# A change to a kernel

A Trainium2 kernel in raw Bass. Each change is traced through the code before it is run; then its result is given, and at the end why.

## The inputs

From the reference program:

~~~python
D_MODEL = 1024
BATCH = 1
SEQ = 512
DEPTH = 1
MEM_LEN = 256
MLA_HEADS = 8
MLA_NOPE_DIM = 64
MLA_ROPE_DIM = 32
MLA_V_DIM = 64
MLA_Q_LORA = 384
MLA_KV_LORA = 256
FOX_HEADS = 8
FOX_HEAD_DIM = 64
MEM_HEADS = 4
MEM_HEAD_DIM = 128
N_BRANCHES = 3
D_FF = 2816
BLOCK_Q = 128
ROPE_THETA = 10000.0
LN_EPS = 1e-5
RMS_EPS = 1e-6
DEEPNORM_ALPHA = (2.0 * DEPTH) ** 0.25
DEEPNORM_BETA = (8.0 * DEPTH) ** -0.25
MLA_W = MLA_HEADS * MLA_V_DIM
FOX_W = FOX_HEADS * FOX_HEAD_DIM
MEM_W = MEM_HEADS * MEM_HEAD_DIM
IN_COLS = MLA_Q_LORA + MLA_KV_LORA + MLA_ROPE_DIM + 3 * FOX_W + FOX_HEADS + MEM_W + N_BRANCHES * D_MODEL
kernel_name = "hybrid_mla_fox_memxattn_macaron_deepnorm"
_drawn_inputs = setup_inputs
def setup_inputs(seed: int = 0) -> dict:
    key = jax.random.key(seed)
    ks = jax.random.split(key, 32)
    L = DEPTH
    def nrm(k, shape, scale):
        return jax.random.normal(k, shape, jnp.float32) * scale
    x = nrm(ks[0], (BATCH, SEQ, D_MODEL), 1.0)
    mem = nrm(ks[1], (BATCH, MEM_LEN, D_MODEL), 1.0)
    start = jax.random.randint(ks[2], (BATCH, 1), 0, 1024, dtype=jnp.int32)
    positions = (start + jnp.arange(SEQ, dtype=jnp.int32)[None, :]).astype(jnp.int32)
    return {
        "x": x,
        "mem": mem,
        "positions": positions,
        "ln1_g": 1.0 + nrm(ks[3], (L, D_MODEL), 0.02),
        "ln1_b": nrm(ks[4], (L, D_MODEL), 0.02),
        "ffn1_w_in": nrm(ks[5], (L, D_MODEL, 2 * D_FF), D_MODEL ** -0.5),
        "ffn1_w_down": nrm(ks[6], (L, D_FF, D_MODEL), D_FF ** -0.5 * DEEPNORM_BETA),
        "w_in": nrm(ks[7], (L, D_MODEL, IN_COLS), D_MODEL ** -0.5),
        "b_gate": nrm(ks[8], (L, N_BRANCHES * D_MODEL), 0.01),
        "mla_q_norm": 1.0 + nrm(ks[9], (L, MLA_Q_LORA), 0.02),
        "mla_w_uq": nrm(ks[10], (L, MLA_Q_LORA, MLA_HEADS * (MLA_NOPE_DIM + MLA_ROPE_DIM)), MLA_Q_LORA ** -0.5),
        "mla_kv_norm": 1.0 + nrm(ks[11], (L, MLA_KV_LORA), 0.02),
        "mla_w_ukv": nrm(ks[12], (L, MLA_KV_LORA, MLA_HEADS * (MLA_NOPE_DIM + MLA_V_DIM)), MLA_KV_LORA ** -0.5),
        "fox_b_f": 2.0 + nrm(ks[13], (L, FOX_HEADS), 0.5),
        "mem_w_kv": nrm(ks[14], (L, D_MODEL, 2 * MEM_W), D_MODEL ** -0.5),
        "w_br_mla": nrm(ks[15], (L, MLA_W, D_MODEL), MLA_W ** -0.5),
        "w_br_fox": nrm(ks[16], (L, FOX_W, D_MODEL), FOX_W ** -0.5),
        "w_br_mem": nrm(ks[17], (L, MEM_W, D_MODEL), MEM_W ** -0.5),
        "w_out": nrm(ks[18], (L, D_MODEL, D_MODEL), D_MODEL ** -0.5 * DEEPNORM_BETA),
        "ln2_g": 1.0 + nrm(ks[19], (L, D_MODEL), 0.02),
        "ln2_b": nrm(ks[20], (L, D_MODEL), 0.02),
        "ffn2_w_in": nrm(ks[21], (L, D_MODEL, 2 * D_FF), D_MODEL ** -0.5),
        "ffn2_w_down": nrm(ks[22], (L, D_FF, D_MODEL), D_FF ** -0.5 * DEEPNORM_BETA),
        "ln3_g": 1.0 + nrm(ks[23], (L, D_MODEL), 0.02),
        "ln3_b": nrm(ks[24], (L, D_MODEL), 0.02),
    }
def setup_inputs(seed=0):
    import zlib
    import numpy as np
    out = dict(_drawn_inputs(seed))
    spreads = {}
    factors = {'ln1_g': 2.942,
     'b_gate': 34.779,
     'mla_q_norm': 8.0,
     'mla_kv_norm': 8.0,
     'fox_b_f': 3.046,
     'ln2_g': 2.806,
     'ln2_b': 2.919,
     'ln3_g': 8.443,
     'ln3_b': 8.278}
    for name, (base, spread) in spreads.items():
        noise = np.random.default_rng([zlib.crc32(name.encode()), seed]).standard_normal(out[name].shape)
        drawn = base * np.exp(spread * noise) if base else spread * noise
        out[name] = __import__('jax').numpy.asarray(drawn.astype(out[name].dtype))
    for name, factor in factors.items():
        out[name] = (out[name] * factor).astype(out[name].dtype)
    return out
~~~

## The kernel

This version passes the check below. Parts that the changes do not touch are left out, as marked.

~~~python
from contextlib import ExitStack
import numpy as np
import concourse.bass as bass
from concourse import mybir
F32 = mybir.dt.float32
F32R = mybir.dt.float32r
I32 = mybir.dt.int32
ALU = mybir.AluOpType
ACT = mybir.ActivationFunctionType
AX = mybir.AxisListType
P = 128
S, D, M = 512, 1024, 256
KD = D // P
NT = S // P
FF = 2816
NF = FF // P
HEADS, MEM_HEADS = 8, 4
NOPE, ROPE, DV = 64, 32, 64
QK_MLA = NOPE + ROPE
QL, KVL = 384, 256
KQ, KKV = QL // P, KVL // P
FOX_W = 512
ALPHA = 2.0 ** 0.25
# ... lines 24 to 33 left out
RING = 4
# ... lines 35 to 37 left out
B_MV = B_MK + 4
B_C = B_MV + 4
B_KF = B_C + KQ + KKV
# ... lines 41 to 46 left out
B_MG = B_FV2 + 2
# ... lines 48 to 50 left out
B_END = B_DN2 + NF
E_MK, E_MV, E_C, E_KF, E_MQ, E_FQK, E_UQ, E_K, E_V, E_FV, E_ALL = 0, 4, 6, 11, 13, 17, 25, 33, 41, 45, 49
J_MEM, J_MLA, J_FOX, J_END = 0, 4, 12, 20
# ... lines 54 to 56 left out
def shape_constants():
    c = np.zeros((P, 8), np.float32)
    half = ROPE // 2
# ... lines 60 to 68 left out
def layer_program(nc, x, mem, positions, ln1_g, ln1_b, ffn1_w_in, ffn1_w_down, w_in, b_gate,
                  mla_q_norm, mla_w_uq, mla_kv_norm, mla_w_ukv, fox_b_f, mem_w_kv, w_br_mla, w_br_fox,
                  w_br_mem, w_out, ln2_g, ln2_b, ffn2_w_in, ffn2_w_down, ln3_g, ln3_b, consts, out):
    with ExitStack() as ctx:
# ... lines 73 to 87 left out
        X = at("X", [P, NT, D], F32, 80 * K1)
        merged = at("merged", [P, KD, S], F32, 80 * K1)
        A = 96 * K1
# ... lines 91 to 93 left out
        Q = at("Q", [P, HEADS, S], F32, A)
        craw = at("craw", [P, KQ + KKV, S], F32, A)
# ... lines 96 to 98 left out
        cqhi = at("cqhi", [P, KQ, S], F32R, A + 20 * K1)
        cqlo = at("cqlo", [P, KQ, S], F32R, A + 26 * K1)
        V = at("V", [P, NT, 512], F32, A + 32 * K1)
        mv = at("mv", [P, 2, 512], F32, A + 32 * K1)
        rms = at("rms", [P, 2, S], F32, A + 36 * K1)
# ... lines 104 to 107 left out
        ckhi = at("ckhi", [P, KKV, S], F32R, A + 56 * K1)
        cklo = at("cklo", [P, KKV, S], F32R, A + 60 * K1)
# ... lines 110 to 116 left out
        T = PB + 5 * K1
        pthi = at("pthi", [P, 1024], F32R, T)
        ptlo = at("ptlo", [P, 1024], F32R, T + 4 * K1)
        res = at("res", [P, 2, D], F32, T)
        tabs = at("tabs", [P, 5, S], F32, 80 * K1)
        rtmp = at("rtmp", [P, S], F32, 90 * K1)
        G = T + 8 * K1
# ... lines 124 to 128 left out
        lng = at("lng", [P, D], F32, G)
        lnb = at("lnb", [P, D], F32, G + 4 * K1)
# ... lines 131 to 139 left out
        SM = Z + 3584
# ... lines 141 to 143 left out
        gq, bf = rms_gain[:, 0:KQ + KKV], rms_gain[:, 5:6]
        moments = at("moments", [P, 16], F32, SM + 160)
        stats = moments[:, 0:12].rearrange("p (a b) -> p a b", b=6)
        mvar, rstd = moments[:, 12:14], moments[:, 14:16]
# ... lines 148 to 151 left out
        ps = ctx.enter_context(nc.psum_tensor("ps", [P, 8, 512], F32))
        spill = nc.dram_tensor("spill_x1", (S, D), F32, kind="Internal").ap()
        def sem(name):
            return ctx.enter_context(nc.semaphore(name))
        w_raw = [sem(f"w_raw{i}") for i in range(RING)]
        w_hi, w_lo = sem("w_hi"), sem("w_lo")
        w_used = sem("w_used")
# ... lines 159 to 163 left out
        sp_out = sem("sp_out")
        f_rows = sem("f_rows")
        y_out = sem("y_out")
        pool_c = sem("pool_c")
        act_c = sem("act_c")
        t_done = sem("t_done")
        t_hi, t_lo = sem("t_hi"), sem("t_lo")
# ... lines 171 to 176 stand in the diff
        pj = sem("pj")
        sq_done, ss_done = sem("sq_done"), sem("ss_done")
        rm_sd, rm_r = sem("rm_sd"), sem("rm_r")
        cn, cn_hi, cn_lo = sem("cn"), sem("cn_hi"), sem("cn_lo")
        tb_v, tb_s = sem("tb_v"), sem("tb_s")
        fg_v, fg_s = sem("fg_v"), sem("fg_s")
        rp = sem("rp")
# ... lines 184 to 196 left out
        def wait(eng, s, v):
            if not isinstance(v, int) or v > 0:
                eng.wait_ge(s, v)
        def apart(eng, *held):
            if any(not isinstance(v, int) for v in held):
# ... lines 202 to 223 left out
        def before(br, i, p):
# ... lines 225 to 229 left out
            n, like, _ = block(B_MG + 16 * br + 2 * p - 2, i)
# ... lines 231 to 238 left out
        def _(sp):
            def load(b, src):
                n, like, lap = b
                apart(sp, n)
                wait(sp, w_lo, n - RING + 1)
# ... lines 244 to 246 left out
                sp.dma_start(dst, src).then_inc(w_raw[like % RING], 16)
# ... lines 248 to 269 left out
            sp.dma_start(cst[:], consts).then_inc(c_in, 16)
            first = up(B_UP1, ffn1_w_in)
            for t in range(2):
                sp.dma_start(X[:, t, :], xv[t]).then_inc(x_in[t], 16)
            load(block(B_UP1), kcols(ffn1_w_in, 0))
            for t in range(2, NT):
                sp.dma_start(X[:, t, :], xv[t]).then_inc(x_in[t], 16)
# ... lines 277 to 279 left out
            sp.dma_start(res[:, :, :], memv).then_inc(m_in, 16)
            with nc.allow_non_contiguous_dma(reason="small per-feature parameters"):
                sp.dma_start(bg[:], b_gate.rearrange("(c p) -> p c", p=P)).then_inc(k_in, 16)
                sp.dma_start(gq[:, 0:KQ], mla_q_norm.rearrange("(c p) -> p c", p=P)).then_inc(k_in, 16)
                sp.dma_start(gq[:, KQ:KQ + KKV], mla_kv_norm.rearrange("(c p) -> p c", p=P)).then_inc(k_in, 16)
                sp.dma_start(bf[0:HEADS, :], fox_b_f.rearrange("(p a) -> p a", a=1)).then_inc(k_in, 16)
            sp.dma_start(pos[64:96, :], positions.partition_broadcast(ROPE)).then_inc(k_in, 16)
# ... lines 287 to 299 left out
            for t in range(NT):
                wait(sp, lnc, 6 * (t + 1))
                sp.dma_start(spill[t * P:(t + 1) * P, :], X[:, t, :]).then_inc(sp_out, 16)
# ... lines 303 to 306 left out
            n, like, lap = block(B_KF)
            wait(sp, w_lo, n - RING + 1)
            kfv = raw[:, n % RING, :].rearrange("p (k m) -> p k m", m=P)
            sp.dma_start(kfv[:, :, 64:96], kcols(w_in, C_KPE, ROPE)).then_inc(w_raw[n % RING], 16)
            with nc.allow_non_contiguous_dma(reason="eight columns"):
                sp.dma_start(kfv[:, :, 96:104], kcols(w_in, C_FLOG, HEADS)).then_inc(kf_in, 16)
# ... lines 313 to 325 left out
            wait(sp, fg_v, 7)
            wait(sp, rp, 12)
            for r0, s0 in ((64, 1), (65, 2), (66, 0), (67, 0), (96, 0), (97, 0), (98, 3), (99, 4)):
                sp.dma_start(Kt[r0:r0 + 1, :, :], tabs[0:HEADS, s0, :]).then_inc(f_rows, 16)
            for b, (w_br, gate) in enumerate(((w_br_mem, 2), (w_br_mla, 0), (w_br_fox, 1))):
# ... lines 331 to 335 left out
            wait(sp, ms_lo, KD)
            wait(sp, sp_out, 16 * NT)
            for t in range(NT):
                sp.dma_start(X[:, t, :], spill[t * P:(t + 1) * P, :]).then_inc(x_in[t], 16)
# ... lines 340 to 345 left out
            wait(sp, lnc, 6 * 2 * NT)
            ln_params(ln3_g, ln3_b)
            with sp.Fori(2, NF // 2) as i:
                second(i)
            dn2 = down(B_DN2, ffn2_w_down)
            with sp.Fori(0, NF // 4) as i:
# ... lines 352 to 361 stand in the diff
            nc.gpsimd.memset(maskF[:], 0.0).then_inc(pool_c, 1)
            nc.gpsimd.memset(ones[:], 1.0).then_inc(pool_c, 1)
            pool.wait_ge(pool_c, 3)
            nc.gpsimd.affine_select(out=ident[:], in_=ident[:], compare_op=ALU.not_equal, fill=1.0, base=0,
                                    pattern=[[-1, P]], channel_multiplier=1).then_inc(pool_c, 1)
            nc.gpsimd.affine_select(out=maskF[:], in_=maskF[:], compare_op=ALU.is_ge, fill=NEG, base=0,
                                    pattern=[[-1, P]], channel_multiplier=1).then_inc(pool_c, 1)
            def low(b):
                n, like, lap = b
                v = wcols(like)
                pool.wait_ge(w_hi, n + 1)
                nc.gpsimd.tensor_tensor(v(wlo), v(raw), v(whi).bitcast(F32), ALU.subtract).then_inc(w_lo, 1)
# ... lines 374 to 381 left out
                for j in range(RING):
                    low(block(B_MG + 3 + j, i))
            for n in range(B_MG + 47, B_OUT + 3):
                low(block(n))
            with pool.Fori(0, (B_END - B_OUT - 3) // RING) as i:
                for j in range(RING):
# ... lines 388 to 393 stand in the diff
                n, like, lap = b
                v = wcols(like)
                act.wait_ge(w_raw[like % RING], lap * 16 + 16)
                if like == B_KF:
                    act.wait_ge(kf_in, 16)
                wait(act, w_used, n - RING + 1)
# ... lines 400 to 405 left out
            def sd(q):
                act.wait_ge(lnc, 6 * q + 3)
                nc.scalar.activation(rstd[:, q % 2:q % 2 + 1], mvar[:, 1:2], ACT.Sqrt,
                                     bias=cst[:, 2:3]).then_inc(ln_sd, 1)
            def up(b0, h0):
                def body(i):
                    for p in range(2):
                        na, la, _ = block(b0 + 2 * p, i)
                        f = i * 2 + p
                        act.wait_ge(w_used, na + 1)
                        wait(act, h_done, f + h0 - 1)
# ... lines 417 to 420 left out
            def hidden_hi(f, slot, h0, after=None):
                apart(act, f)
                act.wait_ge(h_done, f + h0 + 1)
                if after is not None:
                    act.wait_ge(w_used, after)
                nc.scalar.activation(hhi[:, slot, :], row(h, f), ACT.Copy).then_inc(hs_hi, 1)
            def ffn(b0, b1, h0, start):
# ... lines 428 to 433 left out
                with act.Fori(0, 4) as i:
                    for j in range(RING):
                        n, _, _ = block(b1 + j, i)
# ... lines 437 to 441 left out
            def evac(dst, src, done_sem, done, **kw):
                act.wait_ge(done_sem, done)
                nc.scalar.activation(dst, src, ACT.Identity if kw else ACT.Copy, **kw).then_inc(ev, 1)
# ... lines 445 to 539 left out
            def head(kind, J, hd, pair, p, more, nxt, a, b, after=lambda qt: None):
                j = J(0)
                src = v_source(kind, hd)
                apart(act, j)
                wait(act, pv_done, j)
                nc.scalar.activation(v_parts(kind)[0], src, ACT.Copy).then_inc(sv_hi, 1)
                def probs_hi(kb):
                    w = S if kind == "mem" else S - P * kb
                    off = PT_OFF[kind != "mem"][kb]
                    act.wait_ge(pt_done, pt_first(j) + kb + 1)
                    nc.scalar.activation(pthi[:, off:off + w], ps[:, 2 + kb % 2, 0:w],
                                         ACT.Copy).then_inc(ph_done, 1)
                probs_hi(0)
                probs_hi(1)
                after(-1)
                for qt in range(NT):
                    if qt >= 2 and kind != "mem":
                        probs_hi(qt)
                    if more:
                        exponentials(kind, J(1), 1 - p, qt)
                    after(qt)
                if nxt is not None:
                    stage(*nxt)
                a()
                apart(act, j)
                act.wait_ge(pv_done, j + 1)
                if kind == "mem":
                    nc.scalar.activation(MQ[:, hd, :], ps[:, 4 + p, :], ACT.Copy).then_inc(o_done, 1)
                else:
                    t = Q if kind == "mla" else FQK
                    nc.scalar.activation(rows(t, 64 * p, 64 * p + 64, pair), ps[64:128, 4 + p, :],
                                         ACT.Copy).then_inc(oc_done, 1)
                b()
            memory_query(0)
            stage("mem", 0, 0, 0, 0)
            for c, width in enumerate((QL, KVL)):
                act.wait_ge(ss_done, c + 1)
                nc.scalar.activation(rms[:, c, :], ps[:, 2 + c, :], ACT.Sqrt, scale=1.0 / width,
                                     bias=cst[:, 3:4]).then_inc(rm_sd, 1)
# ... lines 579 to 586 left out
            for hd in range(MEM_HEADS):
                n = B_FQK + 2 * hd
                def fill_a():
                    evac(FQK[:, 2 * hd, :], ps[:, 6, :], w_used, n + 1)
                    high(block(n + 4))
                def fill_b():
                    evac(FQK[:, 2 * hd + 1, :], ps[:, 7, :], w_used, n + 2)
                    high(block(n + 5))
                    if hd in (1, 2):
                        for c in (range(KQ) if hd == 1 else range(KQ, KQ + KKV)):
                            act.wait_ge(cn, c + 1)
                            dst = cqhi[:, c, :] if c < KQ else ckhi[:, c - KQ, :]
                            nc.scalar.activation(dst, craw[:, c, :], ACT.Copy).then_inc(cn_hi, 1)
                nxt = ("mem", hd + 2, hd + 2, 0, hd % 2) if hd + 2 < MEM_HEADS else None
                head("mem", lambda d: hd + d, hd, None, hd % 2, hd + 1 < MEM_HEADS, nxt, fill_a, fill_b)
            def split_hi(src, br, c):
                act.wait_ge(o_done, (MEM_HEADS, J_FOX, J_END)[br])
                if br:
                    act.wait_ge(w_used, B_MG + 16 * br)
                nc.scalar.activation(ohi[:, c, :], src[:, c, :], ACT.Copy).then_inc(os_hi, 1)
            for hd in range(HEADS):
                evac(Q[0:QK_MLA, hd, :], ps[0:QK_MLA, hd % 4, :],
                     *((pj, hd + 1) if hd < 7 else (w_used, B_UQ + KQ)))
            for n in range(B_UQ, B_UQ + KQ):
                high(block(n + 4))
            nc.scalar.activation(kh[64:96, :], kf[64:96, :], ACT.Copy).then_inc(kr, 1)
            for n in (B_FV, B_FV + 1):
                high(block(n + 4))
            for c in range(4):
                split_hi(MQ, 0, c)
            for hd in range(HEADS):
                evac(Kt[0:NOPE, hd, :], ps[0:NOPE, hd % 4, :], pj, HEADS + hd)
            for t in range(NT):
                evac(V[:, t, :], ps[:, t, :], *((pj, 2 * HEADS + t) if t < 3 else (w_used, B_UKV + KKV)))
            act.wait_ge(rp, 12)
            act.wait_ge(ev, E_V + NT)
            stage("mla", J_MLA, 0, 0, 0)
            for n in (B_UKV, B_UKV + 1, B_FV2):
                high(block(n + 4))
# ... lines 626 to 633 stand in the diff
                apart(act, g)
                act.wait_ge(w_used, n + 1)
                wait(act, mg_done, g)
                bank = 6
                bcol = (2, 0, 1)[br] * 8
                b_ap = bg[:, bcol + d:bcol + d + 1] if isinstance(d, int) else bg[:, bass.ds(d + bcol, 1)]
                nc.scalar.activation(sig[:], ps[:, bank, :], ACT.Tanh, scale=0.5, bias=b_ap).then_inc(sg_done, 1)
            def branch_heads(kind, br, j0):
                def body(i, last=False):
                    for p in range(2):
                        hd = i * 2 + p
                        prev = before(br, i, p)
                        def after(qt):
                            if prev is not None and qt == -1:
                                n, _, b, d, g = prev
# ... lines 649 to 660 stand in the diff
                            nxt = ("fox", J_FOX + p, p, 0, p) if kind == "mla" else None
                        head(kind, lambda d: i * 2 + (j0 + p + d), hd, i, p, kind == "mla" or not (last and p == 1),
                             nxt, a, lambda: None, after)
                body(0)
# ... lines 665 to 671 stand in the diff
            gate(b, n, d, g)
            high(block(n + 4))
            for c in range(4):
                split_hi(FQK, 2, c)
            high(block(n + 5))
            def merge(i):
                for p in range(2):
                    n, _, _ = block(B_MG + 32 + 2 * p, i)
# ... lines 680 to 702 left out
            with act.Fori(0, 4) as i:
                for j in range(RING):
                    n, _, _ = block(B_DN2 + j, i)
# ... lines 706 to 713 left out
        def _(dve):
            def turned_lo(g, t):
                dve.wait_ge(t_hi, g + 1)
                nc.vector.tensor_tensor(xlo[:, :, t * P:(t + 1) * P],
                                        ps[:, 2 * t:2 * t + 2, :].rearrange("p a (k m) -> p (a k) m", m=P),
                                        xhi[:, :, t * P:(t + 1) * P].bitcast(F32), ALU.subtract).then_inc(t_lo, 1)
            def norm(q):
                t = q % NT
                r = res[:, q % 2, :]
                yv = ps[:, 2 * t:2 * t + 2, :].rearrange("p a n -> p (a n)")
                if t < NT - 1:
                    dve.wait_ge(y_done, (NT - 1) * (q // NT) + t + 1)
                else:
                    dve.wait_ge(w_used, (B_MK, B_UP2, B_END)[q // NT])
# ... lines 728 to 733 stand in the diff
                nc.vector.bn_stats(stats[:, 1, :], r[:, 512:1024]).then_inc(lnc, 1)
                dve.wait_ge(lnc, 6 * q + 2)
# ... lines 736 to 741 stand in the diff
                                               ALU.add).then_inc(lnc, 1)
            def up(b0, h0):
                def body(i):
                    for p in range(2):
                        nb, _, _ = block(b0 + 2 * p + 1, i)
                        f = i * 2 + p
                        dve.wait_ge(sl_done, f + h0 + 1)
                        dve.wait_ge(w_used, nb + 1)
                        nc.vector.scalar_tensor_tensor(row(h, f), stmp[:, p, :], 0.5, ps[:, 2 * p + 1, :],
                                                       ALU.mult, ALU.mult).then_inc(h_done, 1)
                return body
            def hidden_lo(f, slot, h0):
                dve.wait_ge(hs_hi, f + h0 + 1)
                nc.vector.tensor_tensor(hlo[:, slot, :], row(h, f), hhi[:, slot, :].bitcast(F32),
                                        ALU.subtract).then_inc(hs_lo, 1)
            def ffn(b0, b1, h0, start):
                body = up(b0, h0)
# ... lines 759 to 771 left out
            for kb in range(2):
                dve.wait_ge(t_hi, NT + kb + 1)
                nc.vector.tensor_tensor(mTlo[:, :, kb * P:(kb + 1) * P],
                                        ps[:, 4 + 2 * kb:6 + 2 * kb, :].rearrange("p a (k m) -> p (a k) m", m=P),
                                        mThi[:, :, kb * P:(kb + 1) * P].bitcast(F32), ALU.subtract).then_inc(t_lo, 1)
# ... lines 777 to 793 left out
            nc.vector.tensor_scalar(tabs[R, 0, :], pos[R, :], cst[R, 0:1], None, ALU.mult).then_inc(tb_v, 1)
            dve.wait_ge(tb_v, 1)
            nc.vector.tensor_scalar(tabs[R, 1, :], tabs[R, 0, :], 1.0 / two_pi, magic, ALU.mult, ALU.add).then_inc(tb_v, 1)
            dve.wait_ge(tb_v, 2)
            nc.vector.tensor_scalar(tabs[R, 1, :], tabs[R, 1, :], magic, None, ALU.subtract).then_inc(tb_v, 1)
            for n, c in enumerate(parts):
                dve.wait_ge(tb_v, 3 + n)
                nc.vector.scalar_tensor_tensor(tabs[R, 0, :], tabs[R, 1, :], -c, tabs[R, 0, :], ALU.mult,
                                               ALU.add).then_inc(tb_v, 1)
# ... lines 803 to 805 left out
            for c in range(KQ + KKV):
                dve.wait_ge(ev, E_C + c + 1)
                nc.vector.tensor_tensor(csq[:, c, :], craw[:, c, :], craw[:, c, :], ALU.mult).then_inc(sq_done, 1)
            for n, (a, b) in enumerate(((0, 1), (3, 4), (0, 2))):
                dve.wait_ge(sq_done, KQ + KKV + (n if n == 2 else 0))
                nc.vector.tensor_tensor(csq[:, a, :], csq[:, a, :], csq[:, b, :], ALU.add).then_inc(sq_done, 1)
            swap = [(k + ROPE // 2) % ROPE for k in range(ROPE)]
            def rotate(v, t, sin, cos, before):
                wait(dve, rp, before)
                nc.vector.stream_shuffle(t, v, swap).then_inc(rp, 1)
                dve.wait_ge(rp, before + 1)
                nc.vector.tensor_tensor(t, t, sin, ALU.mult).then_inc(rp, 1)
                nc.vector.tensor_tensor(v, v, cos, ALU.mult).then_inc(rp, 1)
                dve.wait_ge(rp, before + 3)
                nc.vector.tensor_tensor(v, v, t, ALU.add).then_inc(rp, 1)
            dve.wait_ge(tb_s, 3)
            dve.wait_ge(ev, E_KF + 2)
# ... lines 823 to 826 left out
            nc.vector.scalar_tensor_tensor(tabs[H8, 3, :], kf[H8, :], 0.0, tabs[H8, 2, :], ALU.min,
                                           ALU.subtract).then_inc(fg_v, 1)
            dve.wait_ge(fg_v, 2)
            nc.vector.tensor_tensor_scan(tabs[H8, 0, :], tabs[H8, 4, :], tabs[H8, 3, :], 0.0, ALU.add,
                                         ALU.add).then_inc(fg_v, 1)
# ... lines 832 to 834 left out
            nc.vector.tensor_tensor(tabs[H8, 2, :], tabs[H8, 0, :], tabs[H8, 1, :], ALU.subtract).then_inc(fg_v, 1)
            nc.vector.tensor_scalar(tabs[H8, 3, :], tabs[H8, 1, :], -1.0, None, ALU.mult)
            dve.wait_ge(fg_v, 5)
            nc.vector.tensor_scalar(tabs[H8, 4, :], tabs[H8, 2, :], -1.0, None, ALU.mult).then_inc(fg_v, 1)
# ... lines 839 to 854 left out
            def v_source(kind, hd):
# ... lines 856 to 858 left out
                if isinstance(hd, int):
                    return t[:, :, hd * DV:(hd + 1) * DV]
                return t[:, :, bass.ds(hd * DV, DV)]
            def row_max(kind, j, p, qt):
                nk = M if kind == "mem" else P * (qt + 1)
                dve.wait_ge(s_done, j * 4 + qt + 1)
                nc.vector.tensor_reduce(nmax[:, 4 * p + qt:4 * p + qt + 1], ps[:, qt % 2, 0:nk], AX.X, ALU.max,
                                        negate=True).then_inc(mx_done, 1)
            def normalise(kind, j, p, qt):
                nk = M if kind == "mem" else P * (qt + 1)
                off = M * qt if kind == "mem" else P * qt * (qt + 1) // 2
                col = slice(4 * p + qt, 4 * p + qt + 1)
                dve.wait_ge(ex_done, j * 4 + qt + 1)
                nc.vector.reciprocal(rinv[:, col], rsum[:, col]).then_inc(rc_done, 1)
                dve.wait_ge(rc_done, j * 4 + qt + 1)
                nc.vector.tensor_scalar(prob[p][:, off:off + nk], prob[p][:, off:off + nk], rinv[:, col], None,
                                        ALU.mult).then_inc(pn_done, 1)
            def first_softmax(kind, j):
                for qt in range(NT):
                    row_max(kind, j, 0, qt)
# ... lines 879 to 885 stand in the diff
                high, low = v_parts(kind)
                nc.vector.tensor_tensor(low, src, high.bitcast(F32), ALU.subtract).then_inc(sv_lo, 1)
                def probs_lo(kb):
                    w = S if kind == "mem" else S - P * kb
                    off = PT_OFF[kind != "mem"][kb]
                    dve.wait_ge(ph_done, pt_first(j) + kb + 1)
                    nc.vector.tensor_tensor(ptlo[:, off:off + w], ps[:, 2 + kb % 2, 0:w],
                                            pthi[:, off:off + w].bitcast(F32), ALU.subtract).then_inc(pl_done, 1)
                probs_lo(0)
                probs_lo(1)
                for qt in range(NT):
                    if qt >= 2 and kind != "mem":
                        probs_lo(qt)
                    if more:
                        row_max(kind, J(1), 1 - p, qt)
                        if qt:
                            normalise(kind, J(1), 1 - p, qt - 1)
                    if between is not None:
# ... lines 904 to 916 stand in the diff
                    nc.vector.tensor_tensor(o, ps[0:64, 4 + p, :], o, ALU.add).then_inc(o_done, 1)
            dve.wait_ge(ev, E_MQ + 1)
            stage("mem", 0, 0, 0, 0)
# ... lines 920 to 944 stand in the diff
                                        ALU.subtract).then_inc(os_lo, 1)
            dve.wait_ge(w_used, B_UQ + KQ)
            for half in range(2):
                hs = slice(4 * half, 4 * half + 4)
                dve.wait_ge(ev, E_UQ + 4 * half + 4)
                rotate(Q[R, hs, :], Kt[R, hs, :], tabs[R, 2:3, :].to_broadcast([ROPE, 4, S]),
                       tabs[R, 3:4, :].to_broadcast([ROPE, 4, S]), 4 + 4 * half)
            dve.wait_ge(kr, 1)
            nc.vector.tensor_tensor(kl[64:96, :], kf[64:96, :], kh[64:96, :].bitcast(F32), ALU.subtract).then_inc(kr, 1)
# ... lines 954 to 959 left out
            def merge(br, n, d, g, ybank):
                dve.wait_ge(sg_done, g + 1)
                dve.wait_ge(w_used, n + 1)
                if br == 0:
                    nc.vector.scalar_tensor_tensor(row(merged, d), sig[:], 1.0, ps[:, ybank, :], ALU.add,
                                                   ALU.mult).then_inc(mg_done, 1)
                else:
                    nc.vector.scalar_tensor_tensor(sig[:], sig[:], 1.0, ps[:, ybank, :], ALU.add, ALU.mult).then_inc(mt_done, 1)
                    dve.wait_ge(mt_done, g - 8 + 1)
                    nc.vector.tensor_tensor(row(merged, d), row(merged, d), sig[:], ALU.add).then_inc(mg_done, 1)
            def merge_before(br, i, p):
                prev = before(br, i, p)
                if prev is not None:
                    n, _, b, d, g = prev
                    merge(b, n + 1, d, g, 7)
            def branch_heads(kind, br, j0):
                def body(i, last=False):
                    for p in range(2):
                        hd = i * 2 + p
                        def fill():
                            merge_before(br, i, p)
                            if br == 1 and isinstance(i, int) and hd == 0:
                                for c in range(4):
                                    split_lo(Q, 1, c)
                        if not last:
                            nxt = (kind, i * 2 + (j0 + p + 2), i * 2 + (p + 2), i + 1, p)
                        else:
                            nxt = ("fox", J_FOX + p, p, 0, p) if kind == "mla" else None
                        head(kind, lambda d: i * 2 + (j0 + p + d), hd, i, p, kind == "mla" or not (last and p == 1),
                             nxt, fill)
# ... lines 990 to 998 left out
            with dve.Fori(0, 4) as i:
                for p in range(2):
                    n, _, _ = block(B_MG + 32 + 2 * p + 1, i)
                    d = i * 2 + p
                    merge(2, n, d, i * 2 + (16 + p), (7, 5)[p])
                    dve.wait_ge(ms_hi, d + 1)
                    nc.vector.scalar_tensor_tensor(row(mlo, d), row(merged, d), 0.5, row(mhi, d).bitcast(F32),
                                                   ALU.mult, ALU.subtract).then_inc(ms_lo, 1)
# ... lines 1007 to 1014 stand in the diff
            def wv(t, like, m=P):
                return t[:, like % RING, :].rearrange("p (k m) -> p k m", m=m)
            def three(k):
                return ((0, 0), (0, 1), (1, 0))[k]
            def product(m, like, out_ap, rh, rl, last, cols=slice(0, P)):
                k, (a, b) = m // 3, three(m % 3)
                return mm(out_ap, wv((whi, wlo)[a], like)[:, k, cols], (rh, rl)[b](k), start=m == 0, stop=m == last)
            def feature_block(b, bank, cols=slice(0, P), rh=None, rl=None, width=S):
                n, like, _ = b
                pe.wait_ge(w_lo, n + 1)
                rh = rh or (lambda k: xhi[:, k, :])
                rl = rl or (lambda k: xlo[:, k, :])
                rows_out = cols.stop - cols.start
                for m in range(3 * KD):
                    ins = product(m, like, ps[0:rows_out, bank, 0:width], rh, rl, 3 * KD - 1, cols)
                ins.then_inc(w_used, 1)
            def turn(g, src, bank, ready=None):
                for k in range(KD):
# ... lines 1033 to 1041 stand in the diff
            def up(b0, h0):
                def body(i):
                    for p in range(2):
                        f = i * 2 + p
                        wait(pe, h_done, f + h0 - 1)
                        feature_block(block(b0 + 2 * p, i), 2 * p)
                        feature_block(block(b0 + 2 * p + 1, i), 2 * p + 1)
                return body
            def first_up(b0, g, between=()):
                for half in range(2):
                    cols = slice(half * (S // 2), (half + 1) * (S // 2))
                    pe.wait_ge(t_lo, g + 2 * half + 2)
                    for j in range(RING):
                        if half == 0:
                            pe.wait_ge(w_lo, b0 + j + 1)
                        for m in range(3 * KD):
                            ins = product(m, b0 + j, ps[:, j, cols], lambda k: xhi[:, k, cols],
                                          lambda k: xlo[:, k, cols], 3 * KD - 1)
                        if half == 1:
                            ins.then_inc(w_used, 1)
                        if half == 0 and j % 2 == 1 and between:
                            turn_tile(1, between[j // 2])
            def hidden(slot):
                return (lambda t: hhi[:, slot, t * P:(t + 1) * P]), (lambda t: hlo[:, slot, t * P:(t + 1) * P])
            def turn_tile(L, t):
                pe.wait_ge(lnc, 6 * (L * NT + t + 1))
# ... lines 1068 to 1073 stand in the diff
                            pe.wait_ge(w_lo, b0 + c + 1)
                        ins = token_block(b0 + c, t, sh, sl, False, c == RING - 1)
                        if t == NT - 1:
                            ins.then_inc(w_used, 1)
                        if t < NT - 1 and c == RING - 1:
                            ins.then_inc(y_done, 1)
                        if t + c == 3 and t >= 2 and L < 2:
                            turn_tile(L, t - 2)
            def down(b1, h0, L):
                def one(b, f, slot, first):
                    n, like, _ = b
                    pe.wait_ge(hs_lo, f + h0 + 1)
                    pe.wait_ge(w_lo, n + 1)
                    sh, sl = hidden(slot)
                    order = (2, 3, 0, 1) if first else range(NT)
                    for t in order:
                        if first and t == 0:
                            pe.wait_ge(h_done, h0 + NF)
                        ins = token_block(like, t, sh, sl, first, False)
                    ins.then_inc(w_used, 1)
# ... lines 1094 to 1120 left out
            pe.wait_ge(ev, E_MK + 2)
            for j in range(4):
                n, like, _ = block(B_MV + j)
# ... lines 1124 to 1130 left out
                ins.then_inc(w_used, 1)
# ... lines 1132 to 1134 left out
            for j in range(KQ + KKV):
                pe.wait_ge(ev, E_MK + min(j + 3, 4))
                feature_block(block(B_C + j), j + 2)
            feature_block(block(B_KF), 7, cols=slice(64, 104))
            def memory_query(j):
                pe.wait_ge(ev, (E_C + 3, E_C + 4, E_C + 5, E_KF + 2)[j])
                feature_block(block(B_MQ + j), 4 + j)
            memory_query(0)
            pe.wait_ge(ev, E_C + 2)
            pe.wait_ge(sq_done, KQ + KKV + 3)
# ... lines 1145 to 1147 left out
            def logits(kind, j, qt):
# ... lines 1149 to 1154 left out
                wait(pe, ex_done, j * 4 + (qt - 1))
# ... lines 1156 to 1163 left out
            def head(kind, J, p, nxt, fill, cuts):
# ... lines 1165 to 1182 left out
                def values(kb):
# ... lines 1184 to 1193 left out
                    hi, lo = pthi[:, off:off + w], ptlo[:, off:off + w]
# ... lines 1195 to 1238 left out
            for hd in range(MEM_HEADS):
                def fill(lo, hi):
                    for m in range(lo, hi):
                        k, m1 = m // 24, m % 24
                        n = B_FQK + 2 * hd + k
                        if m1 == 0:
                            pe.wait_ge(w_lo, n + 1)
                            pe.wait_ge(ev, (E_MQ + 3 + k) if hd == 0 else E_FQK + 2 * (hd - 1) + k + 1)
                        ins = product(m1, n, ps[:, 6 + k, :], lambda k: xhi[:, k, :], lambda k: xlo[:, k, :], 23)
                        if m1 == 23:
                            ins.then_inc(w_used, 1)
# ... lines 1250 to 1269 left out
            def fox_values(j, tiles=range(NT)):
                n = B_FV + j if j < 2 else B_FV2 + j - 2
                pe.wait_ge(w_lo, n + 1)
                for t in tiles:
                    for k in range(2):
                        for a, b in ((0, 0), (0, 1), (1, 0)):
                            ins = mm(ps[:, 4 + t, :], (xhi, xlo)[a][:, 2 * j + k, t * P:(t + 1) * P],
                                     wv((whi, wlo)[b], n, 512)[:, k, :], start=j == 0 and k == 0 and a + b == 0,
                                     stop=j == 3 and k == 1 and a == 1)
                if tiles[-1] == NT - 1:
                    ins.then_inc(w_used, 1)
# ... lines 1281 to 1337 left out
            for kind, br, j0 in (("mla", 0, J_MLA), ("fox", 1, J_FOX)):
                def two_heads(i, last=False):
                    for p in range(2):
                        prev = before(br, i, p)
                        ng, lg, _ = block(B_MG + 16 * br + 2 * p, i)
                        def fill(lo, hi):
                            for m in range(lo, hi):
                                if m >= 12:
                                    gate_part(m - 12, ng, lg, i * 2 + (8 * br + p))
                                elif prev is not None:
                                    n, like, b, _, g = prev
                                    branch_part(m, n + 1, like + 1, b, g)
                        nxt = kind if not (last and p == 1) else ("fox" if kind == "mla" else None)
# ... lines 1351 to 1356 left out
            n, like, b, _, g = before(2, 0, 0)
            for m in range(12):
                branch_part(m, n + 1, like + 1, b, g)
            with pe.Fori(0, 4) as i:
                for p in range(2):
                    ng, lg, _ = block(B_MG + 32 + 2 * p, i)
# ... lines 1363 to 1405 left out
~~~

## The check

Each version is built for the chip and then run in the instruction-level simulator with its race detector on. The run must end, and the outputs must be finite and agree with the reference within bounds. A version can fail by a data race, a semaphore race, a deadlock, NaN or inf, wrong values, a read of memory that it has not written, or a refusal by the build. The simulator fills memory that was never written with NaN and refuses most reads of bytes that still belong to an earlier tile.

## Change 1, to the kernel above

~~~diff
--- before.py
+++ after.py
@@ -171,6 +171,7 @@
         sl_done, h_done = sem("sl_done"), sem("h_done")
         hs_hi, hs_lo = sem("hs_hi"), sem("hs_lo")
         y_done = sem("y_done")
+        x3_done, fin = sem("x3_done"), sem("fin")
         lnc = sem("lnc")
         ln_sd = sem("ln_sd")
         ev = sem("ev")
@@ -352,10 +353,14 @@
                 dn2(i)
             for f in range(NF // 4 * 4, NF):
                 load(block(B_DN2 + f), down_rows(ffn2_w_down, f * P))
-            for t in range(NT):
-                wait(sp, lnc, 6 * (2 * NT + t + 1))
+            for t in range(NT - 1):
+                sp.wait_ge(x3_done, t + 1)
                 sp.dma_start(out[t * P:(t + 1) * P, :], X[:, t, :]).then_inc(y_out, 16)
-            sp.wait_ge(y_out, 16 * NT)
+            for half in range(2):
+                sp.wait_ge(fin, 6 + 2 * half)
+                cols = slice(512 * half, 512 * (half + 1))
+                sp.dma_start(out[3 * P:4 * P, cols], X[:, 3, cols]).then_inc(y_out, 16)
+            sp.wait_ge(y_out, 16 * (NT + 1))
         @blk.gpsimd
         def _(pool):
             nc.gpsimd.memset(ident[:], 0.0).then_inc(pool_c, 1)
@@ -388,6 +393,10 @@
                     low(block(B_OUT + 3 + j, i))
             for n in range(B_OUT + 3 + (B_END - B_OUT - 3) // RING * RING, B_END):
                 low(block(n))
+            for q in range(2 * NT, 3 * NT - 1):
+                pool.wait_ge(lnc, 6 * q + 6)
+                nc.gpsimd.scalar_tensor_tensor(X[:, q % NT, :], res[:, q % 2, :], rstd[:, q % 2:q % 2 + 1], lnb[:],
+                                               ALU.mult, ALU.add).then_inc(x3_done, 1)
         @blk.scalar
         def _(act):
             def high(b):
@@ -626,8 +635,10 @@
             for qt in range(NT):
                 exponentials("mla", J_MLA, 0, qt)
             stage("mla", J_MLA + 1, 1, 0, 1)
-            for t in (2, 0, 3, 1):
+            def fox_values(t):
                 evac(FV[:, t, :], ps[:, 4 + t, :], w_used, B_FV2 + 2)
+            fox_values(2)
+            fox_values(0)
             high(block(B_FV2 + 5))
             act.wait_ge(kr, 2)
             def gate(br, n, d, g):
@@ -649,12 +660,16 @@
                                 gate(b, n, d, g)
                             if prev is not None and qt == 1:
                                 high(block(B_MG + 16 * br + 2 * p + 2, i))
+                            if isinstance(i, int) and i == p == 0 and br == 1 and qt >= 2:
+                                for c in (2 * qt - 4, 2 * qt - 3):
+                                    split_hi(Q, 1, c)
+                            if isinstance(i, int) and i == p == br == 0 and qt in (0, 1):
+                                fox_values(3 - 2 * qt)
                         def a():
                             if prev is not None:
                                 high(block(B_MG + 16 * br + 2 * p + 3, i))
-                            if br == 1 and isinstance(i, int) and hd == 0:
-                                for c in range(4):
-                                    split_hi(Q, 1, c)
+                            elif br == 0:
+                                act.wait_ge(ev, E_ALL)
                         if not last:
                             nxt = (kind, i * 2 + (j0 + p + 2), i * 2 + (p + 2), i + 1, p)
                         else:
@@ -665,7 +680,6 @@
                 with act.Fori(1, 3) as i:
                     body(i)
                 body(3, True)
-            act.wait_ge(ev, E_ALL)
             branch_heads("mla", 0, J_MLA)
             branch_heads("fox", 1, J_FOX)
             n, _, b, d, g = before(2, 0, 0)
@@ -728,6 +742,7 @@
                 dve.wait_ge(x_in[t], 32 if q >= NT else 16)
                 dve.wait_ge(g_in, 32 * (q // NT + 1))
                 wait(dve, lnc, 6 * q)
+                wait(dve, x3_done, q - 2 * NT - 1)
                 nc.vector.scalar_tensor_tensor(r, X[:, t, :], ALPHA, yv, ALU.mult, ALU.add).then_inc(lnc, 1)
                 dve.wait_ge(lnc, 6 * q + 1)
                 nc.vector.bn_stats(stats[:, 0, :], r[:, 0:512])
@@ -736,6 +751,10 @@
                 nc.vector.bn_aggr(mvar, moments[:, 0:12]).then_inc(lnc, 1)
                 dve.wait_ge(ln_sd, q + 1)
                 nc.vector.reciprocal(rstd[:, q % 2:q % 2 + 1], rstd[:, q % 2:q % 2 + 1]).then_inc(lnc, 1)
+                if q >= 2 * NT:
+                    nc.vector.scalar_tensor_tensor(r, r, mvar[:, 0:1], lng[:], ALU.subtract,
+                                                   ALU.mult).then_inc(lnc, 2)
+                    return
                 nc.vector.scalar_tensor_tensor(r, r, mvar[:, 0:1], lng[:], ALU.subtract, ALU.mult).then_inc(lnc, 1)
                 dve.wait_ge(lnc, 6 * q + 5)
                 nc.vector.scalar_tensor_tensor(X[:, t, :], r, rstd[:, q % 2:q % 2 + 1], lnb[:], ALU.mult,
@@ -879,7 +898,7 @@
                     if qt:
                         normalise(kind, j, 0, qt - 1)
                 normalise(kind, j, 0, NT - 1)
-            def head(kind, J, hd, pair, p, more, nxt, fill, between=None):
+            def head(kind, J, hd, pair, p, more, nxt, fill=None, between=None):
                 j = J(0)
                 src = v_source(kind, hd)
                 dve.wait_ge(sv_hi, j + 1)
@@ -904,13 +923,11 @@
                         between(qt)
                 if more:
                     normalise(kind, J(1), 1 - p, NT - 1)
-                if kind != "mem":
+                if fill is not None:
                     fill()
                 if nxt is not None:
                     stage(*nxt)
-                if kind == "mem":
-                    fill()
-                else:
+                if kind != "mem":
                     o = rows(Q if kind == "mla" else FQK, 64 * p, 64 * p + 64, pair)
                     apart(dve, j)
                     dve.wait_ge(oc_done, J(1 - J_MLA))
@@ -920,25 +937,22 @@
             first_softmax("mem", 0)
             stage("mem", 1, 1, 0, 1)
             for hd in range(MEM_HEADS):
-                def reciprocal_rms(part):
-                    cols = slice(part * P, (part + 1) * P)
-                    dve.wait_ge(rm_sd, hd + 1)
-                    nc.vector.reciprocal(rms[:, hd, cols], rms[:, hd, cols]).then_inc(rm_r, 1)
-                def fill():
-                    if hd in (1, 2):
-                        cs = range(KQ) if hd == 1 else range(KQ, KQ + KKV)
+                def between(qt):
+                    if hd < 2:
+                        cols = slice(qt * P, (qt + 1) * P)
+                        dve.wait_ge(rm_sd, hd + 1)
+                        nc.vector.reciprocal(rms[:, hd, cols], rms[:, hd, cols]).then_inc(rm_r, 1)
+                    for c in (((), (), (), ()), ((0,), (1,), (2,), ()), ((), (), (3,), (4,)), ((), (), (), ()))[hd][qt]:
                         dve.wait_ge(rm_r, NT * hd)
-                        for c in cs:
-                            nc.vector.scalar_tensor_tensor(craw[:, c, :], craw[:, c, :], gq[:, c:c + 1],
-                                                           rms[:, 0 if c < KQ else 1, :], ALU.mult,
-                                                           ALU.mult).then_inc(cn, 1)
-                        for c in cs:
-                            hi, lo = (cqhi[:, c, :], cqlo[:, c, :]) if c < KQ else (ckhi[:, c - KQ, :], cklo[:, c - KQ, :])
-                            dve.wait_ge(cn_hi, c + 1)
-                            nc.vector.tensor_tensor(lo, craw[:, c, :], hi.bitcast(F32), ALU.subtract).then_inc(cn_lo, 1)
+                        nc.vector.scalar_tensor_tensor(craw[:, c, :], craw[:, c, :], gq[:, c:c + 1],
+                                                       rms[:, 0 if c < KQ else 1, :], ALU.mult,
+                                                       ALU.mult).then_inc(cn, 1)
+                    for c in (((), (), (), ()), ((), (), (), ()), ((0,), (1,), (2,), ()), ((3,), (4,), (), ()))[hd][qt]:
+                        hi, lo = (cqhi[:, c, :], cqlo[:, c, :]) if c < KQ else (ckhi[:, c - KQ, :], cklo[:, c - KQ, :])
+                        dve.wait_ge(cn_hi, c + 1)
+                        nc.vector.tensor_tensor(lo, craw[:, c, :], hi.bitcast(F32), ALU.subtract).then_inc(cn_lo, 1)
                 nxt = ("mem", hd + 2, hd + 2, 0, hd % 2) if hd + 2 < MEM_HEADS else None
-                head("mem", lambda d: hd + d, hd, None, hd % 2, hd + 1 < MEM_HEADS, nxt, fill,
-                     reciprocal_rms if hd < 2 else None)
+                head("mem", lambda d: hd + d, hd, None, hd % 2, hd + 1 < MEM_HEADS, nxt, between=between)
             def split_lo(src, br, c):
                 dve.wait_ge(os_hi, 4 * br + c + 1)
                 nc.vector.tensor_tensor(olo[:, c, :], src[:, c, :], ohi[:, c, :].bitcast(F32),
@@ -1007,8 +1021,32 @@
             TG2 = TG1 + NT
             layer_norm(1, TG2)
             ffn(B_UP2, B_DN2, NF, 0)
-            for t in range(NT):
+            for t in range(NT - 1):
                 norm(2 * NT + t)
+            q = 3 * NT - 1
+            halves = [slice(0, 512), slice(512, 1024)]
+            dve.wait_ge(x3_done, 2)
+            dve.wait_ge(lnc, 6 * q)
+            for h2 in range(2):
+                if h2 == 0:
+                    dve.wait_ge(y_done, 3 * (NT - 1) + 1)
+                else:
+                    dve.wait_ge(w_used, B_END)
+                nc.vector.scalar_tensor_tensor(res[:, 1, halves[h2]], X[:, 3, halves[h2]], ALPHA, ps[:, 6 + h2, :],
+                                               ALU.mult, ALU.add).then_inc(fin, 1)
+                dve.wait_ge(fin, h2 * 2 + 1)
+                nc.vector.bn_stats(stats[:, h2, :], res[:, 1, halves[h2]]).then_inc(fin, 1)
+            dve.wait_ge(fin, 4)
+            nc.vector.bn_aggr(mvar, moments[:, 0:12]).then_inc(lnc, 3)
+            dve.wait_ge(ln_sd, q + 1)
+            nc.vector.reciprocal(rstd[:, 1:2], rstd[:, 1:2]).then_inc(lnc, 1)
+            for h2 in range(2):
+                r = res[:, 1, halves[h2]]
+                nc.vector.scalar_tensor_tensor(r, r, mvar[:, 0:1], lng[:, halves[h2]], ALU.subtract,
+                                               ALU.mult).then_inc(fin, 1)
+                dve.wait_ge(fin, 2 * h2 + 5)
+                nc.vector.scalar_tensor_tensor(X[:, 3, halves[h2]], r, rstd[:, 1:2], lnb[:, halves[h2]], ALU.mult,
+                                               ALU.add).then_inc(fin, 1)
         @blk.tensor
         def _(pe):
             mm = nc.tensor.matmul
@@ -1033,9 +1071,9 @@
                     ins = nc.tensor.transpose(ps[:, bank + k // 4, (k % 4) * P:(k % 4 + 1) * P],
                                               src[:, k * P:(k + 1) * P], ident[:])
                 ins.then_inc(t_done, 1)
-            def token_block(like, t, sh, sl, start, stop):
+            def token_block(like, t, sh, sl, start, stop, halves=(0, 1)):
                 for a, b in ((sh, whi), (sh, wlo), (sl, whi)):
-                    for half in range(2):
+                    for half in halves:
                         ins = mm(ps[:, 2 * t + half, :], a(t), b[:, like % RING, half * 512:(half + 1) * 512],
                                  start=start and a is sh and b is whi, stop=stop and a is sl)
                 return ins
@@ -1068,6 +1106,15 @@
                 turn(NT + 2 + L * NT + t, X[:, t, :], 2 * t)
             def finish(b0, sources, L):
                 for t in range(NT):
+                    if L == 2 and t == NT - 1:
+                        for half in range(2):
+                            for c, (sh, sl, _, _) in enumerate(sources):
+                                ins = token_block(b0 + c, t, sh, sl, False, c == RING - 1, (half,))
+                                if half == 1:
+                                    ins.then_inc(w_used, 1)
+                            if half == 0:
+                                ins.then_inc(y_done, 1)
+                        return
                     for c, (sh, sl, ready, count) in enumerate(sources):
                         if t == 0:
                             pe.wait_ge(ready, count)
~~~

### Trace

1. Hunks in order.
 - New semaphores `x3_done`, `fin`.
 - SP output: tiles 0 to 2 wait on `x3_done`, tile 3 leaves in two column halves on `fin`; `y_out` target 80.
 - Pool: three `scalar_tensor_tensor` writing `X` from `res`, `rstd`, `lnb`.
 - ACT: FV evacuations 3 and 1 (banks 7, 5) move into the first MLA head; the `E_ALL` wait moves into `a()`; `split_hi(Q, 1, c)` moves to qt 2 and 3 of the first fox head.
 - DVE `norm`: a wait on `x3_done`, and for q >= 8 an early return with `lnc` +2.
 - DVE memory heads: the `fill` work is spread through `between` (`rms`, `craw`, `cqlo`, `cklo`; `rm_r`, `cn`, `cn_lo`).
 - DVE last tile in halves on banks 6 and 7.
 - PE: `token_block` gets `halves`; `finish` splits tile 3 of L == 2.

2. `lnc` counts. At q=8 it starts at 48: 49 (sum), 50 (`bn_stats`), 51 (`bn_aggr`), 52 (`reciprocal`), then +2 gives 54. Pool waits 6*8+6 = 54, and `norm(9)` waits 54. q=9 ends at 60 and q=10 at 66. The last tile waits 66, `bn_aggr` adds 3 to give 69, and `sd(11)` waits 6*11+3 = 69. `reciprocal` gives 70. Every increment is DVE's, so no threshold has two sources. The Trainium skill gives compute increments as 1; whether the builder takes 2 or 3 on a Vector instruction is not printed. A remainder of build risk stays.

3. Could Pool read a `res` or `rstd` slot being reused? `norm(10)` reuses slot 0 after `x3_done` 10-8-1 = 1, which is Pool's q=8. The last tile reuses slot 1 after `x3_done` 2. `sd(10)` and `sd(11)` write `rstd` only after `lnc` values that DVE reaches behind those waits. `norm(9)` waits for 0, but slot 1 was last used by `norm(7)`. `lnb` was awaited by DVE on `g_in`, and Pool inherits that through `lnc`. Pool's four operands are all SBUF fp32, so the no-PSUM rule holds. Each Q7 core touches only its own partitions. Whether `nc.gpsimd.scalar_tensor_tensor` builds is not shown by any printed line.

4. `fin` trips. h2=0: sum to 1, wait 1, stats to 2. h2=1: sum to 3, wait 3, stats to 4. Wait 4, then aggregate. Output half 0: 5, wait 5, 6; half 1: 7, wait 7, 8. SP waits 6 and 8. Question: does the second instruction read `rstd[:, 1:2]` before `reciprocal` lands, since nothing waits for `lnc` 70? The wait on `fin` 5 is met by a Vector instruction queued after the reciprocal; the skill page on VectorE says one intervening DVE op removes the stale read. The printed `norm` leans on the same order with its unsignalled first `bn_stats`. `mvar` is covered by `ln_sd` 12, which follows 69.

5. PE tile 3, L=2. `y_done` after tiles 0 to 2 is 9; `norm(10)` waits 9. Half 0 runs c=0..3 on bank 6, then gives 10; DVE waits 3*3+1 = 10. Half 1 uses bank 7 with four `w_used` increments up to `B_END`. DVE reads bank 6 while PE writes bank 7, so no bank is shared. Each bank keeps its accumulation, since `start` stays False. The `ready` and `w_lo` waits sat at t=0 and have passed. `y_out` gets 3+2 = 5 DMAs, 80 in all.

6. Memory heads. hd=0 makes `rm_r` 1..4, hd=1 makes 5..8. c=0,1,2 at hd=1 wait `rm_r` 4 and read `rms[:, 0]`; c=3,4 at hd=2 wait 8 and read `rms[:, 1]`. ACT's `fill_b` takes `cn` 1..3 at hd=1 and 4, 5 at hd=2. Could DVE hang at hd=2 on `cn_hi` 1? It has already waited `sv_hi` 3, which ACT issues after `fill_b` of hd=1, so no cycle. The same holds for `cn_hi` 4, 5 at hd=3.

7. The low parts of c=3,4 now run in head 3, after both `probs_lo`. `craw` and `Q` both start at A with 2 KiB rows, so `craw[:, 3]` is `Q[:, 3]` and `craw[:, 4]` is `Q[:, 4]`. ACT evacuates `Q[0:96, 3]` on `pj` 4. Formerly head 3's `pl_done` came after those reads; now it does not. The closing order would be PE's wait on `cn_lo` before the UQ products: 5 closes it, 3 would leave a race. That line is left out. The earlier `cn` writes in `craw` follow the squares on DVE itself, and the low writes come later than before.

8. FV evacuations. Order 2, 0, 3, 1 is kept, so each `ev` value means the same tile. Tile 3 (bank 7) and tile 1 (bank 5) are read after ACT's exponentials qt=0 and qt=1 of head 1. Head 0 uses bank 4 for its output and bank 6 for its gate, the two freed first; banks 7 and 5 are next used at p=1. If PE waited for `E_ALL` before head 0's logits, ACT would hang; PE's waits there are left out. `a()` with `prev` None and br 0 waits `E_ALL` = 49 after all four have issued, so it is met.

9. `split_hi(Q, 1, c)` at qt 2 waits `o_done` 12, DVE's end of MLA head 7, before fox head 0 on DVE. It also waits `w_used` B_MG+16, the block B_MG+15 that PE takes as fill items 0..11 of this same head. That block's high part was made at MLA head 6. ACT still owes `probs_hi(3)` at that point, so PE must place items 0..11 before `values(3)`. With 36 fill items cut over the head and these the first third, this fits, though the cuts are not printed. `high` of B_MG+18 at qt 1 already needs B_MG+15. DVE's `split_lo` still follows `os_hi`, and the `ohi` overwrite is closed by `w_used`.

10. Weighing. All printed counts, slots and banks agree. The riskiest new access on printed code is Pool's read of `res` and `rstd`, closed by `wait(dve, x3_done, q - 2 * NT - 1)` and the explicit wait for 2. What remains rests on unprinted lines: PE's `cn_lo` wait for the `craw`/`Q` overlap (a race if short), PE's FV waits, and the builder's view of the Pool instruction and the +2 and +3 increments. No printed line shows a failure, so the forecast is a pass with moderate confidence.

Verdict before the run: it passes the check (chance of passing: 64 in 100).

### Result

The version was refused by the build.

~~~text
ValueError: I-745: Engine Pool is invalid for TensorScalarPtr instruction. Must be DVE. A scalar_tensor_tensor runs only on the Vector engine (DVE), and the compiler refuses the program. Use nc.vector.scalar_tensor_tensor
  line 1450, in kernel: layer_program(nc, *args)
  line 364, in layer_program: @blk.gpsimd
  line 398, in _: nc.gpsimd.scalar_tensor_tensor(X[:, q % NT, :], res[:, q % 2, :], rstd[:, q % 2:q % 2 + 1], lnb[:],
~~~

## Trying a fix

The message names `nc.gpsimd.scalar_tensor_tensor`, line 398, as a TensorScalarPtr instruction on Pool, which the build accepts only on DVE. The change added that call in the Pool loop over q = 8, 9, 10: it scales `res[:, q % 2, :]` by one column of `rstd` and adds `lnb` into `X`. Step 3 left open whether it builds, but did not find it invalid. A repair that keeps the offload can form the same product and sum on Pool with an instruction it takes. `low` already uses `nc.gpsimd.tensor_tensor`, so a multiply by the broadcast column and then an add of `lnb` will do. The add reads what the multiply wrote, so it waits on a new semaphore `x3_mul`. A move to DVE would undo the offload. The other printed `scalar_tensor_tensor` calls are on `nc.vector`.

~~~diff
--- before.py
+++ after.py
@@ -172,5 +172,5 @@
         hs_hi, hs_lo = sem("hs_hi"), sem("hs_lo")
         y_done = sem("y_done")
-        x3_done, fin = sem("x3_done"), sem("fin")
+        x3_mul, x3_done, fin = sem("x3_mul"), sem("x3_done"), sem("fin")
         lnc = sem("lnc")
         ln_sd = sem("ln_sd")
@@ -396,6 +396,8 @@
             for q in range(2 * NT, 3 * NT - 1):
                 pool.wait_ge(lnc, 6 * q + 6)
-                nc.gpsimd.scalar_tensor_tensor(X[:, q % NT, :], res[:, q % 2, :], rstd[:, q % 2:q % 2 + 1], lnb[:],
-                                               ALU.mult, ALU.add).then_inc(x3_done, 1)
+                nc.gpsimd.tensor_tensor(X[:, q % NT, :], res[:, q % 2, :],
+                                        rstd[:, q % 2:q % 2 + 1].to_broadcast([P, D]), ALU.mult).then_inc(x3_mul, 1)
+                pool.wait_ge(x3_mul, q - 2 * NT + 1)
+                nc.gpsimd.tensor_tensor(X[:, q % NT, :], X[:, q % NT, :], lnb[:], ALU.add).then_inc(x3_done, 1)
         @blk.scalar
         def _(act):
~~~

Both replacements are two-tensor fp32 operations in SBUF, the kind Pool already runs. `x3_mul` reaches 1, 2, 3 exactly where Pool waits for it, and `x3_done` still rises once per tile after all reads of `res` and `rstd`, so the DVE and SP waits hold. The broadcast read of one column is the new form on Pool. The refusal came before the DVE and PE blocks were built, so the +2 and +3 increments, the `craw` overlap and the FV order may still hide a fault. Chance of passing: 66 in 100.

The patched version failed with a data race.

~~~text
RaceCondition: Single-core race (core 0)
WRITE(Q_59) without proper synchronization with prior op READ(craw_60) which is DVE instruction #195, but this WRITE is only synchronized with DVE instructions through #194.
Prior Instruction I-2835 : DVE TensorTensor wait:S[cn_hi]>=4 out=[dt.float32r@cklo_74_set:[[1024, 128], [1, 512]]] in=[dt.float32@craw_60_set+1536:[[2560, 128], [1, 512]], dt.float32@ckhi_73_set:[[1024, 128], [1, 512]]] op=AluOpType.subtract  update:S[cn_lo]++1
Current Instruction I-1235 : ACT Activation wait:S[pj]>=4 out=[dt.float32@Q_59_set+1536:[[4096, 96], [1, 512]]] in=[dt.float32@ps_set+1536:[[4096, 96], [1, 512]], 0, 1, 0] func=ActivationFunctionType.Copy  update:S[ev]++1
~~~

### A second try, on top of the first

The build refusal is gone, and a race that it hid now shows. The prior read, I-2835, is DVE's subtraction for c = 3: it waits `cn_hi` 4, reads `craw[:, 3, :]` at byte offset 1536 floats in, and gives `cn_lo` 4. The current write, I-1235, is ACT's evacuation of `Q[0:96, 3, :]` on `pj` 4. `Q` and `craw` both start at A, so those bytes coincide, as step 7 found. The change put the low parts of c = 3 and 4 into memory head 3 at qt 0 and 1, behind both `probs_lo`, so head 3's `pl_done` no longer orders them. PE's left-out waits before `pj` likely cover only the three query chunks. ACT has to see all five `cn_lo` counts before it writes `Q`; one wait before the loop covers `Q[:, 4, :]` too and keeps the change's placement.

~~~diff
--- before.py
+++ after.py
@@ -616,4 +616,5 @@
                     act.wait_ge(w_used, B_MG + 16 * br)
                 nc.scalar.activation(ohi[:, c, :], src[:, c, :], ACT.Copy).then_inc(os_hi, 1)
+            act.wait_ge(cn_lo, KQ + KKV)
             for hd in range(HEADS):
                 evac(Q[0:QK_MLA, hd, :], ps[0:QK_MLA, hd % 4, :],
~~~

The wait for 5 puts both late reads of `craw` before every write of `Q`. It cannot hang: DVE's subtractions need `cn_hi` 4 and 5, which ACT gives in head 2, and the head 3 `ph_done` counts, which ACT gives before this loop. `cn_lo` ends at 5, so nothing uncounted follows. The order of the FV evacuations against left-out PE waits, and the halved last tile, remain the risks. Chance of passing: 77 in 100.

The patched version passed the check.

The run confirms both repairs together for the check; the patched version was not run on a chip. It cures the faults and keeps the last scaling and bias on Pool. "at byte offset 1536 floats in" should count 1536 fp32 elements, 6144 bytes. The likely extent of PE's waits was a guess at left-out lines. "ACT has to see all five `cn_lo` counts before it writes `Q`" is too strict: `Q[:, 3]` needs a count of 4 and `Q[:, 4]` a count of 5. The one wait for 5 also holds back `Q[:, 0]` to `Q[:, 2]`, whose bytes were last read under counts 1 to 3.

## Why change 1 failed

Two rules decide. By the build's message, a `scalar_tensor_tensor` runs only on the Vector engine, whatever memory its operands lie in. Before the change DVE ran this last step of every layer norm itself.

The second fault is one of order between engines. `craw` and `Q` share bytes, so ACT may write `Q[:, 3]` and `Q[:, 4]` only behind DVE's last reads of `craw[:, 3]` and `craw[:, 4]`. A wait met by an earlier Vector instruction says nothing of a later one, and the check's race detector reported the pair for chunk 3. Before the change those reads stood in `fill()` of memory head 2, ahead of head 3's `probs_lo`. PE's products for head 3 likely waited for that `pl_done`, and `pj` carried the order on to ACT. In head 3 the reads come behind both `probs_lo`, so the chain ends too early. The count 5 on `cn_lo` names the last read directly.

On a chip. The build refuses this version, so no program exists and nothing reaches a chip.

The trace in hindsight. Step 3 met the faulty line. It checked that the four operands are SBUF fp32, noted that no printed line shows whether `nc.gpsimd.scalar_tensor_tensor` builds, and went on. Step 10 repeated the doubt and still forecast a pass. Its "No printed line shows a failure" is false, since the refused call is printed in the diff. Legal memory was checked; the engine's right to the instruction was left open. The printed kernel gave a warning: the printed lines of its Pool block use only `memset`, `affine_select` and `tensor_tensor`, while every printed `scalar_tensor_tensor` is on `nc.vector`. That is evidence, not the rule, which only the message states.

Step 2's doubt about increments of 2 and 3 is settled: the patched version keeps both `.then_inc(lnc, 2)` and the `.then_inc(lnc, 3)`, and it passes.

Step 7 found the second fault's place and named what would close it, but left it to PE's unprinted wait.

Step 9 blurs two counts: `high` of B_MG+18 waits for `w_used` B_MG+15, one block short of the B_MG+16 that `split_hi` needs.

To carry over. When a change moves an operation to Pool, check that the builder allows that very instruction on Pool, apart from whether its operands lie in legal memory. A `scalar_tensor_tensor` is accepted only on the Vector engine, while the fp32 `tensor_tensor` subtract, mult and add on SBUF operands used here build on Pool. When a change moves a read later, check that whatever next writes those bytes is still ordered behind the read, by a wait for the read itself or for something that still comes after it, and not only by a wait for an instruction that used to follow it.
